# A change to a kernel

A Trainium2 kernel in Tile. Each change is traced through the code before it is run; then its result is given, and at the end why.

## The inputs

From the reference program:

~~~python
D_MODEL = 1024
BATCH = 1
SEQ = 256
DEPTH = 2
HEAD_DIM = 64
RET_HEADS = 4
FOX_HEADS = 4
RWKV_HEADS = 4
RET_W = RET_HEADS * HEAD_DIM
FOX_W = FOX_HEADS * HEAD_DIM
RWKV_W = RWKV_HEADS * HEAD_DIM
RET_CHUNK = 128
FOX_BLOCK = 128
ROPE_BASE = 10000.0
DECAY_LORA = 64
AAA_LORA = 64
GATE_LORA = 128
N_BRANCH = 3
D_FF = -(-(8 * D_MODEL) // (3 * 256)) * 256
NORM_EPS = 1e-6
RET_GN_EPS = 1e-5
RWKV_GN_EPS = 64e-5
RET_COLS = 4 * RET_W
FOX_COLS = 3 * FOX_W + FOX_HEADS
RWKV_COLS = 3 * RWKV_W + DECAY_LORA + AAA_LORA + GATE_LORA
GATE_COLS = N_BRANCH * D_MODEL
IN_COLS = RET_COLS + FOX_COLS + RWKV_COLS + GATE_COLS
kernel_name = "hybrid_retention_fox_rwkv7_gated_block"
_drawn_inputs = setup_inputs
def setup_inputs(seed: int = 0) -> dict:
    key = jax.random.key(seed)
    ks = jax.random.split(key, 32)
    f32 = jnp.float32
    nrm = lambda k, shape, s: (jax.random.normal(k, shape, f32) * s)
    L, D = DEPTH, D_MODEL
    return {
        "x": nrm(ks[0], (BATCH, SEQ, D), 1.0),
        "mix_norm": 1.0 + nrm(ks[1], (L, D), 0.02),
        "w_in": nrm(ks[2], (L, D, IN_COLS), D ** -0.5),
        "ret_gn": 1.0 + nrm(ks[3], (L, RET_W), 0.02),
        "fox_q_norm": 1.0 + nrm(ks[4], (L, HEAD_DIM), 0.02),
        "fox_k_norm": 1.0 + nrm(ks[5], (L, HEAD_DIM), 0.02),
        "fox_f_bias": 2.0 + nrm(ks[6], (L, FOX_HEADS), 0.5),
        "rwkv_mu": jax.random.uniform(ks[7], (L, RWKV_COLS), f32),
        "rwkv_w0": nrm(ks[8], (L, RWKV_W), 0.5),
        "rwkv_w2": nrm(ks[9], (L, DECAY_LORA, RWKV_W), 0.1),
        "rwkv_a0": nrm(ks[10], (L, RWKV_W), 0.1),
        "rwkv_a2": nrm(ks[11], (L, AAA_LORA, RWKV_W), 0.1),
        "rwkv_g2": nrm(ks[12], (L, GATE_LORA, RWKV_W), GATE_LORA ** -0.5),
        "rwkv_k_k": 0.85 + nrm(ks[13], (L, RWKV_W), 0.02),
        "rwkv_k_a": 1.0 + nrm(ks[14], (L, RWKV_W), 0.02),
        "rwkv_r_k": nrm(ks[15], (L, RWKV_W), 0.1),
        "rwkv_gn": 1.0 + nrm(ks[16], (L, RWKV_W), 0.02),
        "p_ret": nrm(ks[17], (L, RET_W, D), RET_W ** -0.5),
        "p_fox": nrm(ks[18], (L, FOX_W, D), FOX_W ** -0.5),
        "p_rwkv": nrm(ks[19], (L, RWKV_W, D), RWKV_W ** -0.5),
        "w_out": nrm(ks[20], (L, D, D), D ** -0.5),
        "ffn_norm": 1.0 + nrm(ks[21], (L, D), 0.02),
        "w_gate_up": nrm(ks[22], (L, D, 2 * D_FF), D ** -0.5),
        "w_down": nrm(ks[23], (L, D_FF, D), D_FF ** -0.5),
    }
def setup_inputs(seed=0):
    import zlib
    import numpy as np
    out = dict(_drawn_inputs(seed))
    spreads = {}
    factors = {'ret_gn': 6.434,
     'fox_q_norm': 8.0,
     'fox_k_norm': 8.0,
     'rwkv_k_k': 64.0,
     'rwkv_k_a': 5.611,
     'rwkv_gn': 6.255,
     'ffn_norm': 4.565}
    for name, (base, spread) in spreads.items():
        noise = np.random.default_rng([zlib.crc32(name.encode()), seed]).standard_normal(out[name].shape)
        drawn = base * np.exp(spread * noise) if base else spread * noise
        out[name] = __import__('jax').numpy.asarray(drawn.astype(out[name].dtype))
    for name, factor in factors.items():
        out[name] = (out[name] * factor).astype(out[name].dtype)
    return out
~~~

## The kernel

This version passes the check below. Parts that the changes do not touch are left out, as marked.

~~~python
from contextlib import ExitStack, nullcontext
import numpy as np
import concourse.bass as bass
import concourse.tile as tile
from concourse import mybir
F32 = mybir.dt.float32
F32R = mybir.dt.float32r
I32 = mybir.dt.int32
BF16 = mybir.dt.bfloat16
AF = mybir.ActivationFunctionType
ALU = mybir.AluOpType
AX = mybir.AxisListType
P = 128
T = 256
DM = 1024
KT = DM // P
DEPTH = 2
HD = 64
DFF = 2816
FT = DFF // P
C = 64
NC = T // C
B = 32
Q = 16
NEG = 1e30
HALF_EXP = -0.5 * float(np.exp(-0.5))
AHEAD = 3
SM = 4
PINS = set()
GUESS = 0x5F08D980
PACE = {'lg': 3, 'pm': 0, 'fox6': 0.0, 'rwkv25': 0.0, 'hp_piece': 4.0, 'hp_gemm': 0.0, 'hp_rwkv': 0.0, 'hp_fox': 0.0, 'hp_ret': 0.0, 'hp_merge': 44.0, 'hp_turn': 0.0, 'gemms0': 3.04, 'gemms1': 3.31, 'gemms2': 5.65, 'gemms3': 3.34, 'gemms4': 32.96, 'gemms5': 10.98, 'rwkv0': 10.21, 'rwkv1': 11.2, 'rwkv2': 8.93, 'rwkv3': 1.29, 'rwkv4': 4.68, 'rwkv5': 0.99, 'rwkv6': 10.9, 'rwkv7': 6.78, 'rwkv8': 3.67, 'rwkv9': 15.39, 'rwkv10': 0.0, 'rwkv11': 0.1, 'rwkv12': 0.0, 'rwkv13': 4.53, 'rwkv14': 10.11, 'rwkv15': 3.46, 'rwkv16': 46.63, 'rwkv17': 6.78, 'rwkv18': 7.88, 'rwkv19': 1.76, 'fox0': 6.98, 'fox2': 4.26, 'fox3': 4.47, 'fox4': 9.38, 'ret0': 2.57, 'ret1': 2.4, 'ret2': 16.22, 'rwkv24': 0.61, 'rwkv22': 8.91, 'rwkv23': 25.79, 'rwkv20': 4.99, 'fox5': 10.77, 'ret4': 6.18, 'ret3': 0.0}
# ... lines 32 to 59 left out
CONSTS = _consts()
C_SHAPE = {"tri": (2, T), "retmask": (4, T), "tinit": (8, Q), "smask": (2, T)}
FETCHED = ("retmask", "cos", "sin", "tinit", "smask")
C_ORDER = [k for k in CONSTS if k not in FETCHED] + list(FETCHED)
C_OFF = {}
_o = 0
for _k in C_ORDER:
    C_OFF[_k] = (_o, CONSTS[_k].shape[1])
    _o += CONSTS[_k].shape[1]
    if _k == C_ORDER[-len(FETCHED) - 1]:
        C_RES = _o
C_TOT = _o
PARAMS = [("mixg", 8), ("ffng", 8), ("mu", 8), ("w0", 2), ("a0", 2), ("kk", 2), ("ka", 2), ("rk", 2),
          ("rgn", 2), ("retgn", 2), ("fq", 1), ("fk", 1), ("fb", 4), ("w2a2", 256), ("g2", 256)]
P_OFF = {}
# ... lines 75 to 78 left out
P_TOT = _o
P_RES = P_OFF["w2a2"][0]
N_IN = 7
def pack_inputs(inp, depth=DEPTH):
    f = {k: np.asarray(v) for k, v in inp.items()}
    out = {}
    def fm(a, n):
        return a.reshape(n, P).T
    out["xt"] = np.ascontiguousarray(f["x"][0].T.reshape(KT, P, T).transpose(1, 0, 2))
    out["const"] = np.concatenate([CONSTS[k] for k in C_ORDER], 1)
    pr = []
    for l in range(depth):
        fb = np.broadcast_to(f["fox_f_bias"][l][None, :], (P, 4))
        cols = {
# ... lines 93 to 96 left out
            "fq": np.tile(f["fox_q_norm"][l], 2)[:, None], "fk": np.tile(f["fox_k_norm"][l], 2)[:, None],
            "fb": fb, "w2a2": np.concatenate([f["rwkv_w2"][l], f["rwkv_a2"][l]], 0), "g2": f["rwkv_g2"][l],
        }
        pr.append(np.concatenate([cols[k] for k, _ in PARAMS], 1))
    out["par"] = np.ascontiguousarray(np.stack(pr))
    def tiles(w, cols, nk):
        return w[:, cols].reshape(nk, P, -1, P).transpose(1, 2, 0, 3)
    R, F, W, G = 0, 1024, 1024 + 772, 1024 + 772 + 1024
# ... lines 105 to 139 left out
class Kernel:
    def __init__(self, ctx, tc, d, depth=DEPTH, debug=None):
# ... lines 142 to 145 left out
        self.cp = e(tc.tile_pool(name="cp", bufs=1))
        self.raw = e(tc.tile_pool(name="raw", bufs=3))
        self.spl = e(tc.tile_pool(name="spl", bufs=4))
        self.xp = e(tc.tile_pool(name="xp", bufs=4))
        self.ps = e(tc.tile_pool(name="ps", bufs=4, space=bass.MemoryType.PSUM))
        self.dr = e(tc.tile_pool(name="dr", bufs=1, space=bass.MemoryType.DRAM))
        self.uid, self.pend = 0, None
        zero = self.cp.tile([P, T], mybir.dt.bfloat16, name="zero")
        nc.vector.memset(zero, 0.0)
        pz = self.ps.tile([P, T], F32, tag="sm", bufs=SM, name="pz")
        for _ in range(20):
            self.mmul(pz, zero[:, 0:P], zero, start=True, stop=True)
        par = [self.cp.tile([P, P_RES], F32, name=f"par{l}") for l in range(depth)]
# ... lines 159 to 161 left out
        w = [self.raw.tile([P, 2080], F32, tag="raw", name=self.nm("raw")) for _ in range(3)]
        nc.sync.dma_start(w[0][:, 0:1024 + KT], d["x0"])
        self.first = self.halves(w[0][:, 512:1024])
        self.gain = w[0][:, 1024:1024 + KT], self.cp.tile([P, KT], F32, name="gain0")
# ... lines 166 to 171 left out
        self.par = par
        self.con = con = self.cp.tile([P, C_RES], F32, name="con")
# ... lines 174 to 182 left out
        self.sink = self.cp.tile([P, 1], F32, name="sink")
# ... lines 184 to 186 left out
    def halves(x):
        return x[:, 0:2 * T].rearrange("p (a t) -> p a t", a=2)
    def xtile(self, name):
        return self.xp.tile([P, 2, T], F32, tag="x", bufs=5, name=name)
    def pinned(self, ins):
        if self.pend in PINS:
            self.tc.keep_in_program_order(ins)
        self.pend = None
        return ins
    def mmul(self, *a, **k):
        return self.pinned(self.nc.tensor.matmul(*a, **k))
    def trans(self, *a, **k):
        return self.pinned(self.nc.tensor.transpose(*a, **k))
    def queue(self, ins, other):
        self.tc.add_manual_dep(ins.ins, other.ins.name, mybir.DependencyInfo(mybir.DependencyClass.NoSync, mybir.DependencyReason.DATA),
                               reason="order")
    def pad(self, pool, n):
        self.nc.gpsimd.memset(pool.tile([P, n], F32, tag="pad", bufs=1, name=self.nm("pad")), 0.0)
    def load_rest(self):
        self.nc.sync.dma_start(self.xt[3], self.d["xt"][:, 6:8, :])
        self.nc.sync.dma_start(self.con, self.d["const"][:, 0:C_RES])
        self.nc.sync.dma_start(self.par[0], self.d["par"][0, :, 0:P_RES])
        self.cast = self.nc.gpsimd.tensor_copy(self.identb, self.c["ident"])
        self.nc.gpsimd.tensor_copy(self.maskb, self.c["foxmask"])
        for l in range(1, self.depth):
            self.nc.sync.dma_start(self.par[l], self.d["par"][l, :, 0:P_RES])
        self.nc.sync.dma_start(self.xt[0], self.d["xt"][:, 0:2, :])
    def dc(self, k):
        o, n = C_OFF[k]
        v = self.d["const"][:, o:o + n]
        return v.rearrange("p (a b) -> p a b", a=C_SHAPE[k][0]) if k in C_SHAPE else v
    def prm(self, l, k, i=0, n=1):
        o, w = P_OFF[k]
        return self.par[l][:, o + i:o + i + n]
    def nm(self, s):
        self.uid += 1
        return f"{s}_{self.uid}"
# ... lines 224 to 253 left out
    def early(self, name):
        n = int(PACE[name])
        return self.tc.high_priority(n) if n > 0 else nullcontext()
    def piece(self):
        with self.early("hp_piece"):
            self._piece()
    def _piece(self):
        nc = self.nc
        if not self.raws:
            src, n, width, o = self.jobs.pop(0)
            if hasattr(src, "shape") and src.shape[-1] == n * width:
                raw = self.raw.tile([P, 2080], F32, tag="raw", name=self.nm("raw"))
# ... lines 266 to 273 left out
        hi = self.spl.tile([P, 1056], F32R, tag="whi", name=self.nm("whi"))
        lo = self.spl.tile([P, 1056], F32R, tag="wlo", name=self.nm("wlo"))
# ... lines 276 to 278 left out
    def block(self):
        return self.cur.pop(0)
    def refill(self, held=0):
        while len(self.ready) <= max(AHEAD - held, 0) and (self.jobs or self.raws):
            self.piece()
        self.cur = self.ready.pop(0)
        self.mid = max(1, 3 * len(self.cur) // 8)
    def mm3(self, out, w, x, first, last, late=False):
        nc = self.nc
        (wh, wl), (xh, xl) = w, x
        self.mmul(out, wh, xh, start=first, stop=False)
        if late:
            wh, wl, xh, xl = wl, wh, xl, xh
        self.mmul(out, wh, xl, start=False, stop=False)
        self.mmul(out, wl, xh, start=False, stop=last)
    def gemm_pair(self, xs, tag="mm", hook=None, at=None):
        ps = self.ps.tile([P, 2, T], F32, tag=tag, bufs=8 - SM if tag == "mm" else SM, name=self.nm("mm"))
# ... lines 296 to 306 left out
    def gemm_halves(self, xs, kcut=None, hook=None, tag="mm"):
        ps = [self.ps.tile([P, T], F32, tag=tag, bufs=8 - SM if tag == "mm" else SM, name=self.nm("mm")) for _ in range(2)]
# ... lines 309 to 320 left out
        for lo, hi in ((0, kcut), (kcut, n)):
# ... lines 322 to 327 left out
    def first_pairs(self, xs):
        ps = [self.ps.tile([P, 2, T], F32, tag=t, bufs=n, name=self.nm("mm")) for t, n in (("sm", SM), ("sm", SM), ("mm", 8 - SM), ("mm", 8 - SM))]
# ... lines 330 to 349 left out
    def gemm_quad(self, xs):
        ps = [self.ps.tile([P, 2, T], F32, tag="mm", bufs=8 - SM, name=self.nm("mm")) for _ in range(2)]
        for kk in range(KT // 2):
            for j in range(2):
                for m in range(2):
                    for k in range(2 * kk, 2 * kk + 2):
                        if not self.cur:
                            self.refill()
                        self.mm3(ps[j][:, m, :], self.block(), xs[k], k == m == 0, k == KT - 1 and m == 1)
        return ps
    @staticmethod
    def run(gen):
        while True:
            try:
                next(gen)
            except StopIteration as e:
                return e.value
    def rsqrt(self, ss, scale, eps, name, op=ALU.add):
        nc = self.nc
        shape = list(ss.shape)
        z, y, u = (self.xp.tile(shape, F32, tag=f"{t}_{name}", bufs=1, name=self.nm(t)) for t in "zyu")
# ... lines 371 to 383 left out
    def head_sums(self, sq, out):
        for t in range(2):
            for a in range(2):
                self.mmul(out[:, t, 2 * a:2 * a + 2], sq[:, a, t * P:(t + 1) * P], self.c["sel"], start=True, stop=True)
    def spread(self, y, out):
        nc = self.nc
        ex = self.t2.tile([P, 2, 4, HD], F32, tag="t2", name=self.nm("ex"))
        nc.scalar.copy(ex, y.unsqueeze(3).broadcast_to([P, 2, 4, HD]))
        for a in range(2):
            for t in range(2):
                self.trans(out[:, a, t * P:(t + 1) * P], ex[:, t, 2 * a:2 * a + 2, :].rearrange("p h d -> p (h d)"),
                                    self.c["ident"])
    def split(self, pool, src, shape, tags, engine=None):
        nc = self.nc
        hi = pool.tile(shape, F32R, tag=tags[0], name=self.nm("hi"))
        lo = pool.tile(shape, F32R, tag=tags[1], name=self.nm("lo"))
        hf = hi.bitcast(F32)
        nc.scalar.copy(hi, src)
        (engine or nc.vector).tensor_tensor(out=lo, in0=src, in1=hf, op=ALU.subtract)
        return hi, lo
    def norm_start(self, l, gname):
        self.nl, self.ng, self.xs, self.sums = l, gname, [], 0
        self.acc = self.xp.tile([P, 2, T], F32, tag="acc", bufs=1, name=self.nm("acc"))
    def norm_add(self, j, sums=True, first=False):
        nc = self.nc
        x = self.first if first else self.xt[j]
        hi = self.xp.tile([P, 2, T], F32R, tag="xh", name=self.nm("xh"))
        lo = self.xp.tile([P, 2, T], F32R, tag="xl", name=self.nm("xl"))
# ... lines 412 to 427 left out
    def norm_sum(self, j):
        nc = self.nc
        self.sums += 1
        if j == 0:
            first = self.nl == 0 and self.ng == "mixg"
            nc.scalar.activation(self.acc, self.first if first else self.xt[j], AF.Square)
        else:
            sq = self.xp.tile([P, 2, T], F32, tag="sq", bufs=1, name=self.nm("sq"))
            nc.scalar.activation(sq, self.xt[j], AF.Square)
            nc.vector.tensor_tensor(out=self.acc, in0=self.acc, in1=sq, op=ALU.add)
    def rstd(self):
# ... lines 439 to 442 left out
        tot = self.xp.tile([P, T], F32, tag="tot", bufs=1, name=self.nm("tot"))
        nc.vector.tensor_tensor(out=tot, in0=acc[:, 0, :], in1=acc[:, 1, :], op=ALU.add)
        pn = self.ps.tile([P, 2], F32, tag="sm", bufs=SM, name=self.nm("pn"))
# ... lines 446 to 449 left out
        self.dg = dg = self.xp.tile([P, T], F32, tag="tot", bufs=1, name=self.nm("dg"))
        for t in range(2):
            nc.vector.tensor_scalar(out=dg[:, t * P:(t + 1) * P], in0=self.c["ident"], scalar1=rn[:, t:t + 1], scalar2=None, op0=ALU.mult)
    def replicate(self):
        nc = self.nc
        pss = self.ps.tile([P, T], F32, tag="sm", bufs=SM, name=self.nm("pss"))
        self.mmul(pss, self.c["tri"][:, 0, P:], self.dg, start=True, stop=True)
        self.rs = self.xp.tile([P, T], F32, tag="rs", bufs=1, name=self.nm("rstd"))
        nc.scalar.copy(self.rs, pss)
    def mm3n(self, out, x, w, s, first, last):
        nc = self.nc
        (wh, wl), (xh, xl) = w, x
        self.mmul(out, xh[:, s], wh, start=first, stop=False)
        self.mmul(out, xh[:, s], wl, start=False, stop=False)
        self.mmul(out, xl[:, s], wh, start=False, stop=last)
    def gemm_n(self, width, xs, name="mv"):
        ps = [self.ps.tile([P, width], F32, tag="mm", bufs=8 - SM, name=self.nm(name)) for _ in range(2)]
        for k in range(KT):
            if not self.cur:
                self.refill()
            w = self.block()
            for t in range(2):
                self.mm3n(ps[t], xs[k], w, slice(t * P, (t + 1) * P), k == 0, k == KT - 1)
            if len(self.cur) == self.mid:
                yield
        return ps
    @staticmethod
    def parts(ps):
        return ((i, ps[i]) for i in range(2)) if isinstance(ps, list) else ((slice(0, 2), ps),)
    def bs(self, ap, o):
        return ap if isinstance(o, int) else self.b2(ap)
    def b2(self, ap):
        return ap.unsqueeze(1).broadcast_to([P, 2, T])
    def layer(self, l):
# ... lines 484 to 493 left out
        with ExitStack() as st:
            e = st.enter_context
            self.big = e(tc.tile_pool(name="big", bufs=1))
            self.pad(self.big, 24)
            self.t2 = e(tc.tile_pool(name="t2", bufs=13))
            self.sm = e(tc.tile_pool(name="sm", bufs=1))
# ... lines 500 to 527 left out
        def step(n):
            try:
                with self.early("hp_" + n):
                    clock[n] += next(run[n])
            except StopIteration:
                del run[n], clock[n]
            for m, g in self.start:
                run[m], clock[m] = g, clock["gemm"]
            self.start = []
# ... lines 537 to 541 left out
    def gemms(self, l, xs, rstd, rn):
# ... lines 543 to 545 left out
        for _ in self.fox_in(l, xs, rn, fx):
# ... lines 547 to 549 left out
        for _ in self.ret_in(l, xs, rstd, rn, rt):
# ... lines 551 to 554 left out
        def gate(b, c):
            ps = yield from self.gemm_pair(xs)
            g = gates[b, c] = self.big.tile([P, 2, T], F32, tag="gate", bufs=8, name=self.nm("gate"))
            nc.vector.tensor_tensor(out=g, in0=ps, in1=self.b2(rstd), op=ALU.mult)
            nc.scalar.activation(g, g, AF.Tanh, scale=0.5)
        def merge(bb, c):
            y = [(self.y[bb][0][:, k, :], self.y[bb][1][:, k, :]) for k in range(2)]
            ps = self.run(self.gemm_pair(y))
            g, m = gates[bb, c], gates[0, c]
            with self.early("hp_merge"):
                nc.vector.scalar_tensor_tensor(out=g, in0=g, scalar=1.0, in1=ps, op0=ALU.add, op1=ALU.mult)
                if bb:
                    nc.vector.tensor_tensor(out=m, in0=m, in1=g, op=ALU.add)
            if bb == 2:
                with self.early("hp_turn"):
                    hi, lo = self.split(self.t2, m, [P, 2, T], ("t2", "t2"))
                self.mx.extend((hi[:, i, :], lo[:, i, :]) for i in range(2))
# ... lines 572 to 591 left out
    def ffn(self, l):
        tc, nc, d = self.tc, self.nc, self.d
        xs = self.xs
        hs = []
        last = l + 1 == self.depth
        with ExitStack() as st:
            e = st.enter_context
            hp = e(tc.tile_pool(name="hp", bufs=1))
            self.pad(hp, 16)
            ft = e(tc.tile_pool(name="ft", bufs=3))
            for j in range(FT // 2):
# ... lines 603 to 610 left out
                t = ft.tile([P, 2, T], F32, tag="t", name=self.nm("t"))
# ... lines 612 to 616 left out
                h = ft.tile([P, 2, T], F32, tag="h", name=self.nm("h"))
# ... lines 618 to 623 left out
            for j in range(4):
                ps = self.gemm_halves(hs) if j == 3 else self.run(self.gemm_pair(hs))
                t = None if last else ft.tile([P, 2, T], F32, tag="t", name=self.nm("t"))
# ... lines 627 to 637 left out
    def t512(self, name, dt=F32):
        return self.t2.tile([P, 2, T], dt, tag="t2", name=self.nm(name))
    def rwkv_in(self, l, xs, rstd, first):
        nc = self.nc
        rav = self.big.tile([P, 2 * NC, 3 * C], F32, tag="q6", bufs=1, name=self.nm("rav"))
# ... lines 643 to 649 left out
        om = self.sm.tile([P, 8], F32, name="om")
        nc.gpsimd.tensor_scalar(out=om, in0=self.prm(l, "mu", 0, 8), scalar1=-1.0, scalar2=1.0, op0=ALU.mult, op1=ALU.add)
        for j in range(4):
            ps = first[j] if j < len(first) else self.run(self.gemm_pair(xs))
            pj = self.big.tile([P, 2, T + 1], F32, tag="pj", bufs=2, name=self.nm("pj"))
# ... lines 655 to 664 left out
    def ch(ap):
        return ap.rearrange("p a (c t) -> p (a c) t", t=C)
    def rwkv(self, l, rw):
        nc, c = self.nc, self.c
        r, k, v, wg, rav, lora = rw
        big, sm = self.big, self.sm
        pt = lambda n: self.ps.tile([P, 2, T], F32, tag="sm", bufs=SM, name=self.nm(n))
        ch = self.ch
        fl = lambda t: t.rearrange("p a t -> p (a t)")
        xw = sm.tile([P, T], F32, name="xw")
        nc.scalar.activation(xw[:64, :], wg[0:64, 0, :], AF.Tanh)
        sg = sm.tile([P, T], F32, name="sg")
# ... lines 677 to 680 left out
        self.pend = "pw"
        pw, pa = pt("pw"), pt("pa")
# ... lines 683 to 685 left out
        hb = sm.tile([P, 12], F32, name="hb")
# ... lines 687 to 693 left out
        self.pend = "pg"
# ... lines 695 to 705 left out
        pp = big.tile([P, 2 * NC, C + 1], F32, name="pdec")
# ... lines 707 to 716 left out
        pn = self.ps.tile([P, 2, 4], F32, tag="sm", bufs=SM, name=self.nm("pnk"))
        self.pend = "pnk"
# ... lines 719 to 722 left out
        self.pend = "pss"
# ... lines 724 to 726 left out
        bk = big.tile([P, 2 * NC, 2 * C], F32, tag="q4", bufs=7, name=self.nm("bk"))
        hs = (slice(0, 64), slice(64, P))
# ... lines 729 to 733 left out
        for h in range(2):
            nc.vector.scalar_tensor_tensor(out=bk[hs[h], :, h * C:(1 + h) * C], in0=ch(ka)[hs[h]], scalar=0.5,
                                           in1=ch(pinv)[hs[h]], op0=ALU.mult, op1=ALU.mult)
        k2 = self.t512("k2")
        for i in range(2):
            nc.scalar.activation(k2[:, i, :], ta[:, i, :], AF.Identity, scale=hb[:, 4 + i:5 + i], bias=hb[:, 6 + i:7 + i])
        nc.vector.tensor_tensor(out=k2, in0=k2, in1=k, op=ALU.mult)
        for h in range(2):
            nc.vector.tensor_tensor(out=bk[hs[h], :, (1 - h) * C:(2 - h) * C], in0=ch(k2)[hs[h]], in1=ch(pinv)[hs[h]], op=ALU.mult)
        nc.vector.tensor_tensor(out=rav[:, :, 0:C], in0=ch(r), in1=pp[:, :, 1:], op=ALU.mult)
        for h in range(2):
            nc.scalar.copy(rav[hs[h], :, (2 - h) * C:(3 - h) * C], ch(v)[hs[h]])
        rs = self.t2.tile([P, 2, NC, C], F32, tag="t2", name=self.nm("rs"))
        r4 = rav.rearrange("p (a c) x -> p a c x", a=2)
        p4 = pp.rearrange("p (a c) x -> p a c x", a=2)
        pend = p4[:, :, 0:NC - 1, C:C + 1].broadcast_to([P, 2, NC - 1, C])
        nc.vector.tensor_tensor(out=rs[:, :, 1:, :], in0=r4[:, :, 1:, 0:C], in1=pend, op=ALU.mult)
        yield PACE["rwkv5"]
# ... lines 752 to 755 left out
        self.pend = "pb"
        pb = pt("pb")
        self.mmul(fl(pb), c["bones"], fl(rkk), start=True, stop=True)
        bon = self.t512("bon")
        nc.vector.tensor_tensor(out=bon, in0=v, in1=pb, op=ALU.mult)
        yield PACE["rwkv7"]
        NU = 4 * NC
        unit = lambda a, q, h: (a * NC + q) * 2 + h
        gg = big.tile([P, NU, 3 * C], F32, name="gg")
        for a in range(2):
            self.pend = "pgm"
            pg2 = [self.ps.tile([P, NC, 2 * C], F32, tag="sm", bufs=SM, name=self.nm("pgm")) for _ in range(2)]
            for q in range(NC):
                cols = (rav[hs[0], a * NC + q, 0:2 * C],
                        rav[hs[1], a * NC + q, :].rearrange("p (x t) -> p x t", t=C)[:, 0:3:2, :])
                for h in range(2):
                    self.mmul(pg2[h][:, q, :], bk[hs[h], a * NC + q, :], cols[h], start=True, stop=True)
            for h in range(2):
                nc.vector.tensor_tensor(out=gg[:, unit(a, 0, h):unit(a + 1, 0, 0):2, C:], in0=pg2[h],
                                        in1=c["gmask"].unsqueeze(1).broadcast_to([P, NC, 2 * C]), op=ALU.mult)
        yield PACE["rwkv8"]
        NP = 2 * NC
        d1 = self.dr.tile([4, 2, NP, Q, Q], F32, name=f"d1_{l}")
        d2 = self.dr.tile([4, 2, NP, Q, Q], F32, name=f"d2_{l}")
        for h in range(2):
            for b in range(4):
                o = b * Q
                nc.sync.dma_start(d1[b, h].rearrange("u s t -> s u t"), gg[64 * h + o:64 * h + o + Q, h::2, 2 * C + o:2 * C + o + Q])
        lt = big.tile([P, Q, Q], F32, name="lt")
        for g4 in range(2):
            nc.sync.dma_start(lt[g4 * 64:(g4 + 1) * 64].rearrange("p s t -> p (s t)"), d1.rearrange("b h u s t -> (b h u) (s t)"))
        nc.gpsimd.memset(lt.rearrange("p s t -> p (s t)")[:, 0:Q * Q:Q + 1], 1.0)
        ti = big.tile([P, 8, Q], F32, name="ti")
        nc.sync.dma_start(ti, self.dc("tinit"))
        tb = big.tile([P, NP, 2, C], F32, tag="q4", bufs=7, name=self.nm("tb"))
        nc.gpsimd.memset(tb, 0.0)
        nn = self.t2.tile([P, NP, C], F32, tag="t2", name=self.nm("nn"))
        for h in range(2):
            nc.vector.tensor_tensor(out=nn[hs[h]], in0=gg[hs[h], h::2, 2 * C:],
                                    in1=c["nmask"][hs[h]].unsqueeze(1).broadcast_to([64, NP, C]), op=ALU.mult)
        idn = c["ident"]
        ma = big.tile([P, NP, 2 * C], F32, tag="q4", bufs=7, name=self.nm("ma"))
        uw = big.tile([P, NU, C], F32, tag="q4", bufs=7, name=self.nm("uw"))
        for which in range(2):
            for a in range(2):
                self.pend = "ptr"
                ptr = self.ps.tile([P, 2 * NC, 64], F32, tag="sm", bufs=SM, name=self.nm("ptr"))
                for q in range(NC):
                    src = bk[:, a * NC + q, :] if which else rav[:, a * NC + q, C:]
                    self.trans(ptr[:, 2 * q:2 * q + 2, :].rearrange("p h d -> p (h d)"), src, idn)
                if which:
                    nc.scalar.copy(gg[:, a * NP:(a + 1) * NP, 0:C], ptr)
                else:
                    mean = sm.tile([P, 2 * NC], F32, tag="mean", bufs=2, name=self.nm("mean"))
                    nc.vector.tensor_reduce(out=mean, in_=ptr, axis=AX.X, op=ALU.add)
                    for h in range(2):
                        nc.scalar.copy(ma[hs[h], a * NC:(a + 1) * NC, C:], ptr[hs[h], h::2, :])
                        o = hs[1 - h]
                        nc.vector.scalar_tensor_tensor(out=uw[o, a * NP + h:(a + 1) * NP:2, :], scalar=-1.0 / HD, in1=ptr[o, h::2, :],
                                                       in0=mean[o, h::2].unsqueeze(2).broadcast_to([64, NC, 64]),
                                                       op0=ALU.mult, op1=ALU.add)
            yield PACE["rwkv9"]
        yield PACE["rwkv10"]
        tmp = big.tile([P, 8, Q], F32, name="ttmp")
        for i in range(1, Q):
            n = i + 1
            nc.vector.tensor_tensor(out=tmp[:, :, 0:n], in0=ti[:, :, 0:n],
                                    in1=lt[:, 0:n, i].unsqueeze(1).broadcast_to([P, 8, n]), op=ALU.mult)
            nc.vector.tensor_reduce(out=ti[:, :, i], in_=tmp[:, :, 0:n], axis=AX.X, op=ALU.add)
            if i % 6 == 0:
                yield PACE["rwkv11"]
        for g4 in range(2):
            nc.sync.dma_start(d2.rearrange("b h u c j -> (b h u) c j")[:, g4 * 8:(g4 + 1) * 8, :].rearrange("q c j -> q (c j)"),
                              ti[g4 * 64:(g4 + 1) * 64].rearrange("p c j -> p (c j)"))
        for h in range(2):
            for b in range(4):
                o = b * Q
                nc.sync.dma_start(tb[64 * h + o:64 * h + o + Q, :, h, o:o + Q], d2[b, h].rearrange("u c j -> c u j"))
        yield PACE["rwkv12"]
        dn = self.t2.tile([P, NP, C], F32, tag="t2", name=self.nm("dn"))
        for h in range(2):
            nc.vector.transpose(dn[hs[h]], tb[hs[h], :, h, :])
        yield PACE["rwkv24"]
        yield PACE["rwkv25"]
        px, pm = (self.ps.tile([P, NP, C], F32, tag="sm", bufs=SM, name=self.nm(n)) for n in ("pn1", "pm"))
        self.pend = "pn1"
        for p in range(NP):
            for h in (1, 0):
                o = hs[1 - h]
                for k in range(2):
                    if k:
                        ins = self.mmul(pm[o, p, :], gg[hs[h], 2 * p + 1 - h, 2 * C:], uw[hs[h], 2 * p + 1 - h, :], start=True, stop=True,
                                        tile_position=(64 * h, 64 - 64 * h))
                    else:
                        ins = self.mmul(px[hs[h], p, :], nn[hs[h], p, :], dn[hs[h], p, :], start=True, stop=True,
                                        tile_position=(64 * h, 64 * h))
                    if p or k or not h:
                        self.tc.keep_in_program_order(ins)
        vn = self.t2.tile([P, NP, C], F32, tag="t2", name=self.nm("vn"))
        nc.scalar.copy(vn, px)
        nc.scalar.copy(ma[:, :, 0:C], pm)
        yield PACE["rwkv13"]
        self.pend = "pn2"
        px = self.ps.tile([P, NP, C], F32, tag="sm", bufs=SM, name=self.nm("pn2"))
        for p in range(NP):
            for h in range(2):
                self.mmul(px[hs[h], p, :], vn[hs[h], p, :], tb[hs[h], p, h, :], start=True, stop=True, tile_position=(64 * h, 64 * h))
        t1 = self.t2.tile([P, NP, B], F32, tag="t2", name=self.nm("t1"))
        lo, hi = (slice(0, B), slice(64, 64 + B)), (slice(B, C), slice(64 + B, P))
        for h in range(2):
            nc.vector.tensor_tensor(out=tb[hs[h], :, h, :], in0=tb[hs[h], :, h, :], in1=px[hs[h]], op=ALU.add)
            nc.vector.transpose(t1[lo[h]], tb[lo[h], :, h, 0:B])
        yield PACE["rwkv23"]
        v1 = self.t2.tile([P, NP, B], F32, tag="t2", name=self.nm("v1"))
        self.pend = "px1"
        px = self.ps.tile([P, NP, B], F32, tag="sm", bufs=SM, name=self.nm("px1"))
        for p in range(NP):
            for h in (1, 0):
                self.mmul(px[hi[h], p, :], gg[lo[h], 2 * p + h, 2 * C + B:], t1[lo[h], p, :], start=True, stop=True,
                                 tile_position=(64 * h, 64 * h + B))
        for h in range(2):
            nc.scalar.copy(v1[hi[h]], px[hi[h]])
        yield PACE["rwkv22"]
        self.pend = "px2"
        px = self.ps.tile([P, NP, B], F32, tag="sm", bufs=SM, name=self.nm("px2"))
        for p in range(NP):
            for h in (1, 0):
                self.mmul(px[lo[h], p, :], v1[hi[h], p, :], tb[hi[h], p, h, B:], start=True, stop=True,
                                 tile_position=(64 * h + B, 64 * h))
        for h in range(2):
            nc.scalar.copy(tb[lo[h], :, h, B:], px[lo[h]])
        yield PACE["rwkv14"]
        wa, pus = self.t2.tile([P, NP, C], F32, tag="t2", name=self.nm("wa")), []
        for a in range(2):
            self.pend = "pu"
            pu = self.ps.tile([P, NC, 2 * C], F32, tag="sm", bufs=SM, name=self.nm("pu"))
            for q in range(NC):
                self.mmul(pu[:, q, :], tb[:, a * NC + q].rearrange("p h t -> p (h t)"), ma[:, a * NC + q, :], start=True, stop=True)
            pus.append(pu)
            nc.scalar.copy(wa[:, a * NC:(a + 1) * NC, :], pu[:, :, C:])
        for a, pu in enumerate(pus):
            for h in range(2):
                nc.scalar.copy(uw[hs[h], a * NP + h:(a + 1) * NP:2, :], pu[hs[h], :, 0:C])
        yield PACE["rwkv15"]
        ar = big.tile([P, 2, NC, 2 * C], F32, tag="q4", bufs=7, name=self.nm("ar"))
        for a in (1, 0):
            self.pend = "par"
            pa = self.ps.tile([P, NC - 1, 2 * C], F32, tag="sm", bufs=SM, name=self.nm("par"))
            for q in range(1, NC):
                for h in range(2):
                    u = unit(a, q, h)
                    self.mmul(pa[hs[h], q - 1, :], wa[hs[h], a * NC + q, :], gg[hs[h], u, 0:2 * C], start=True, stop=True,
                                     tile_position=(h * 64, h * 64))
            nc.vector.tensor_tensor(out=ar[:, a, 1:, :], in0=pa, op=ALU.mult,
                                    in1=p4[:, a, 0:NC - 1, C:C + 1].broadcast_to([P, NC - 1, 2 * C]))
        nc.vector.tensor_tensor(out=ar[:, :, 1:, C:], in0=ar[:, :, 1:, C:], in1=rs[:, :, 1:, :], op=ALU.add)
        yield PACE["rwkv16"]
        self.pend = "pU"
        pu = self.ps.tile([P, 2, NC - 1, 64], F32, tag="sm", bufs=SM, name=self.nm("pU"))
        for q in range(NC - 1):
            for a in range(2):
                for h in range(2):
                    u = unit(a, q, h)
                    self.mmul(pu[hs[h], a, q, :], gg[:, u, 0:C], uw[:, u, :], start=q == a == 0, stop=q == NC - 2 and a == 1,
                                     tile_position=(0, h * 64))
        py = [self.ps.tile([P, 2, 2, C], F32, tag="sm", bufs=SM, name=self.nm("py")) for _ in range(2)]
        for q2 in range(NC // 2):
            for a in range(2):
                for h in range(2):
                    for e in range(2):
                        u = unit(a, 2 * q2 + e, h)
                        self.mmul(py[h][hs[e], q2, a, :], gg[:, u, C:2 * C], uw[:, u, :], start=q2 == a == 0, stop=False,
                                         tile_position=(0, e * 64))
        us = self.t2.tile([P, 2, NC - 1, 64], F32, tag="t2", name=self.nm("us"))
        nc.scalar.copy(us, pu)
        S = [us[:, :, 0, :]]
        yield PACE["rwkv17"]
        for q in range(1, NC - 1):
            self.pend = "pS"
            pS = self.ps.tile([P, 2, 64], F32, tag="sm", bufs=SM, name=self.nm("pS"))
            for a in range(2):
                for h in range(2):
                    self.mmul(pS[hs[h], a, :], ar[hs[h], a, q, 0:C], S[q - 1][hs[h], a, :], start=True, stop=True,
                              tile_position=(h * 64, h * 64))
                nc.vector.scalar_tensor_tensor(out=us[:, a, q, :], in0=S[q - 1][:, a, :], scalar=pp[:, a * NC + q - 1, C:C + 1],
                                               in1=us[:, a, q, :], op0=ALU.mult, op1=ALU.add)
            ns = sm.tile([P, 2, 64], F32, tag="S", bufs=NC - 2, name=self.nm("S"))
            nc.vector.tensor_tensor(out=ns, in0=us[:, :, q, :], in1=pS, op=ALU.add)
            S.append(ns)
            yield PACE["rwkv17"]
        self.pend = "py"
        for q2 in (1, 0):
            for a in range(2):
                for e in (1, 0):
                    for h in range(2):
                        q = 2 * q2 + e
                        if q:
                            self.mmul(py[h][hs[e], q2, a, :], ar[hs[h], a, q, C:], S[q - 1][hs[h], a, :], start=False,
                                             stop=q2 == 1 - e and a == 1, tile_position=(64 * h, e * 64))
        yield PACE["rwkv18"]
        ysq = self.t512("ysq")
# ... lines 957 to 959 left out
        pn = sm.tile([P, 2, 4], F32, name="yss")
        nc.vector.tensor_reduce(out=pn, in_=ysq, axis=AX.X, op=ALU.add)
        y = self.rsqrt(pn, 1.0 / HD, 64e-5, "rv")
        for h in range(2):
            nc.vector.tensor_tensor(out=ysq[:, :, h::2, :], in0=py[h], in1=y[:, :, h::2].unsqueeze(3).broadcast_to([P, 2, 2, HD]),
                                    op=ALU.mult)
        yield PACE["rwkv19"]
        self.pend = "pv"
# ... lines 968 to 978 left out
    def fox_in(self, l, xs, rn, got):
        nc = self.nc
        ps = yield from self.gemm_n(512, xs, "mqk")
        ss = self.sm.tile([P, 2, 8], F32, name="fss")
        for t in range(2):
            sq = self.t2.tile([P, 8, HD], F32, tag="t2", name=self.nm("fsq"))
# ... lines 985 to 991 left out
        for t in range(2):
            n = self.t2.tile([P, 8, HD], F32, tag="t2", name=self.nm("fn"))
# ... lines 994 to 998 left out
        z = self.sm.tile([P, 2, 4], F32, name="fz")
# ... lines 1000 to 1004 left out
    def fox(self, l, fx):
        nc, c = self.nc, self.c
        qk, v, z = fx
        big, sm = self.big, self.sm
        pt = lambda n, shape: self.ps.tile(shape, F32, tag="sm", bufs=SM, name=self.nm(n))
        na, lf = sm.tile([P, 2, 4], F32, name="na"), sm.tile([P, 2, P], F32, name="lf")
# ... lines 1011 to 1015 left out
        qa = big.tile([P, 4, T], F32, tag="qa", bufs=2, name=self.nm("qa"))
        ka = big.tile([P, 4, T], F32, tag="qa", bufs=2, name=self.nm("ka"))
        halves = ((slice(0, 64), 64, 96), (slice(64, P), 0, 32))
        for h, (rows, ra, rb) in enumerate(halves):
# ... lines 1020 to 1024 left out
        self.pend = "pc"
# ... lines 1026 to 1028 left out
        for h, (rows, ra, rb) in enumerate(halves):
# ... lines 1030 to 1044 left out
        pT0 = big.tile([P, 4, T], F32, tag="q4", bufs=7, name=self.nm("pT0"))
        pT1 = self.t2.tile([P, 4, P], F32, tag="t2", name=self.nm("pT1"))
        for t in range(2):
            n = P * (t + 1)
            lg = big.tile([P, 4, T], F32, tag="q4", bufs=7, name=self.nm("lg"))
            nmx = sm.tile([P, 4], F32, tag="nmx", bufs=2, name=self.nm("nmx"))
            sums = sm.tile([P, 4], F32, tag="sums", bufs=2, name=self.nm("sums"))
# ... lines 1052 to 1064 left out
            rc = sm.tile([P, 4], F32, tag="rc", bufs=2, name=self.nm("rc"))
# ... lines 1066 to 1082 left out
        self.pend = "pyf"
        py = pt("pyf", [P, 2, T])
# ... lines 1085 to 1087 left out
    def rows_out(self, py, v, p0, p1):
        for a in (1, 0):
            for first, t, q, p in ((True, 1, slice(P, T), p1), (False, 0, slice(P, T), p0), (True, 0, slice(0, P), p0)):
                for i in (1, 0):
                    h = 2 * a + i
                    self.mmul(py[i * 64:i * 64 + 64, a, q], v(t, h), p[:, h, :] if t else p[:, h, q], start=first,
                                          stop=not first or q.start == 0)
    def ret_in(self, l, xs, rstd, rn, got):
        nc = self.nc
        qk = self.big.tile([P, 4, T], F32, tag="q4", bufs=7, name=self.nm("rqk"))
# ... lines 1098 to 1101 left out
        ps = yield from self.gemm_pair(xs)
        nc.vector.tensor_tensor(out=g, in0=ps, in1=self.b2(rstd), op=ALU.mult)
        pv = yield from self.gemm_n(256, xs)
        v = self.t2.tile([P, 2, 4, 64], F32, tag="t2", name=self.nm("rv"))
# ... lines 1106 to 1108 left out
    def ret(self, l, rt):
        nc, c = self.nc, self.c
        qk, g, v = rt
        big, sm = self.big, self.sm
        fl = lambda t: t.rearrange("p a t -> p (a t)")
        b4 = lambda ap: ap.unsqueeze(1).broadcast_to([P, 4, T])
        sw = big.tile([P, 4, T], F32, tag="q4", bufs=7, name=self.nm("rsw"))
# ... lines 1116 to 1125 left out
        vm = sm.tile([P, 2, 4], F32, name="vm")
# ... lines 1127 to 1133 left out
        gh = sm.tile([P, 2], F32, name="rgh")
        nc.gpsimd.tensor_scalar(out=gh, in0=self.prm(l, "retgn", 0, 2), scalar1=0.5, scalar2=None, op0=ALU.mult)
        sc = big.tile([P, 4, T], F32, tag="q4", bufs=7, name=self.nm("rsc"))
        sc1 = self.t2.tile([P, 4, P], F32, tag="t2", name=self.nm("rsc1"))
        rmask = big.tile([P, 4, T], F32, tag="q4", bufs=7, name=self.nm("rmask"))
        nc.sync.dma_start(rmask, self.dc("retmask"))
        for a in range(2):
            self.pend = "psc"
            ps = [self.ps.tile([P, 384], F32, tag="sm", bufs=SM, name=self.nm("psc")) for _ in range(2)]
# ... lines 1143 to 1151 left out
        self.pend = "pyr"
        py = self.ps.tile([P, 2, T], F32, tag="sm", bufs=SM, name=self.nm("pyr"))
# ... lines 1154 to 1159 left out
        pn = self.ps.tile([P, 2, 4], F32, tag="sm", bufs=SM, name=self.nm("pnr"))
        self.pend = "pnr"
# ... lines 1162 to 1164 left out
        rs = self.ps.tile([P, 2, T], F32, tag="sm", bufs=SM, name=self.nm("pvr"))
        self.pend = "pvr"
# ... lines 1167 to 1172 left out
    def dbg(self, name, l, t):
        ap = self.debug.get((name, l))
        if ap is not None:
            o = self.t512("dbg")
            self.nc.vector.tensor_copy(o, t)
            self.nc.sync.dma_start(ap, o)
def build(tc, d, depth=DEPTH, debug=None):
    with ExitStack() as ctx:
        k = Kernel(ctx, tc, d, depth, debug)
        for l in range(depth):
            k.layer(l)
def kernel(**inputs):
# ... lines 1185 to 1189 left out
    for n, a in packed.items():
        arrays[f"in_{n}"] = a
        d[n] = nc.dram_tensor(f"in_{n}", a.shape, mybir.dt.from_np(a.dtype), kind="ExternalInput").ap()
    d["out"] = nc.dram_tensor("out_0_dram", (P, KT, T), F32, kind="ExternalOutput").ap()
# ... lines 1194 to 1199 left out
~~~

## The check

Each version is built for the chip and then run in the instruction-level simulator with its race detector on. The run must end, and the outputs must be finite and agree with the reference within bounds. A version can fail by a data race, a semaphore race, a deadlock, NaN or inf, wrong values, a read of memory that it has not written, or a refusal by the build. The simulator fills memory that was never written with NaN and refuses most reads of bytes that still belong to an earlier tile. Tile gives a tile its slot at its first write; tiles of one tag take their slots in the order in which the code first writes them, while other ready work may be reordered; a deadlock over slots is found when the kernel is built. The race detector takes semaphore waits and drains, with what follows from them, as order. Queue order serves between TensorE's matmuls and transposes, except in the row-tile case below; on another engine it does not order a compute instruction's write after an earlier compute instruction's read, whatever the distance. It also counts as data races, when nothing orders them, two engines on one PSUM bank and 32-partition quadrant, reads included; two matmuls from different row tiles of one tiling mode into one bank and quadrant; and two Pool instructions in which different Q7 cores both read or both write the same 16 partitions, the cores being counted from each operand's start partition. A wait on an engine's compute instruction covers its earlier compute instructions. Most reads of SBUF or PSUM bytes last written under another tensor's name are refused, padding included.

## Change 1, to the kernel above

~~~diff
--- before.py
+++ after.py
@@ -787,7 +787,7 @@
         nc.gpsimd.memset(lt.rearrange("p s t -> p (s t)")[:, 0:Q * Q:Q + 1], 1.0)
         ti = big.tile([P, 8, Q], F32, name="ti")
         nc.sync.dma_start(ti, self.dc("tinit"))
-        tb = big.tile([P, NP, 2, C], F32, tag="q4", bufs=7, name=self.nm("tb"))
+        tb = self.t2.tile([P, NP, C], F32, tag="t2", name=self.nm("tb"))
         nc.gpsimd.memset(tb, 0.0)
         nn = self.t2.tile([P, NP, C], F32, tag="t2", name=self.nm("nn"))
         for h in range(2):
@@ -830,11 +830,10 @@
         for h in range(2):
             for b in range(4):
                 o = b * Q
-                nc.sync.dma_start(tb[64 * h + o:64 * h + o + Q, :, h, o:o + Q], d2[b, h].rearrange("u c j -> c u j"))
+                nc.sync.dma_start(tb[64 * h + o:64 * h + o + Q, :, o:o + Q], d2[b, h].rearrange("u c j -> c u j"))
         yield PACE["rwkv12"]
         dn = self.t2.tile([P, NP, C], F32, tag="t2", name=self.nm("dn"))
-        for h in range(2):
-            nc.vector.transpose(dn[hs[h]], tb[hs[h], :, h, :])
+        nc.vector.transpose(dn, tb)
         yield PACE["rwkv24"]
         yield PACE["rwkv25"]
         px, pm = (self.ps.tile([P, NP, C], F32, tag="sm", bufs=SM, name=self.nm(n)) for n in ("pn1", "pm"))
@@ -855,59 +854,72 @@
         nc.scalar.copy(vn, px)
         nc.scalar.copy(ma[:, :, 0:C], pm)
         yield PACE["rwkv13"]
+        pr = slice(0, NC), slice(NC, NP)
+        turned = (slice(0, P), 0, slice(0, P)), (hs[0], 1, hs[1]), (hs[1], 1, hs[0])
         self.pend = "pn2"
         px = self.ps.tile([P, NP, C], F32, tag="sm", bufs=SM, name=self.nm("pn2"))
-        for p in range(NP):
+        for q in range(NC):
             for h in range(2):
-                self.mmul(px[hs[h], p, :], vn[hs[h], p, :], tb[hs[h], p, h, :], start=True, stop=True, tile_position=(64 * h, 64 * h))
+                for a in range(2):
+                    p = a * NC + q
+                    self.mmul(px[hs[h ^ a], p, :], vn[hs[h], p, :], tb[hs[h], p, :], start=True, stop=True, tile_position=(64 * h, 64 * (h ^ a)))
         t1 = self.t2.tile([P, NP, B], F32, tag="t2", name=self.nm("t1"))
         lo, hi = (slice(0, B), slice(64, 64 + B)), (slice(B, C), slice(64 + B, P))
+        for rows, a, src in turned:
+            nc.vector.tensor_tensor(out=tb[rows, pr[a], :], in0=tb[rows, pr[a], :], in1=px[src, pr[a], :], op=ALU.add)
         for h in range(2):
-            nc.vector.tensor_tensor(out=tb[hs[h], :, h, :], in0=tb[hs[h], :, h, :], in1=px[hs[h]], op=ALU.add)
-            nc.vector.transpose(t1[lo[h]], tb[lo[h], :, h, 0:B])
+            nc.vector.transpose(t1[lo[h]], tb[lo[h], :, 0:B])
         yield PACE["rwkv23"]
         v1 = self.t2.tile([P, NP, B], F32, tag="t2", name=self.nm("v1"))
         self.pend = "px1"
         px = self.ps.tile([P, NP, B], F32, tag="sm", bufs=SM, name=self.nm("px1"))
-        for p in range(NP):
+        for q in range(NC):
             for h in (1, 0):
-                self.mmul(px[hi[h], p, :], gg[lo[h], 2 * p + h, 2 * C + B:], t1[lo[h], p, :], start=True, stop=True,
-                                 tile_position=(64 * h, 64 * h + B))
-        for h in range(2):
-            nc.scalar.copy(v1[hi[h]], px[hi[h]])
+                for a in range(2):
+                    p = a * NC + q
+                    self.mmul(px[hi[h ^ a], p, :], gg[lo[h], 2 * p + h, 2 * C + B:], t1[lo[h], p, :], start=True, stop=True,
+                                     tile_position=(64 * h, 64 * (h ^ a) + B))
+        for a in range(2):
+            for h in range(2):
+                nc.scalar.copy(v1[hi[h], pr[a], :], px[hi[h ^ a], pr[a], :])
         yield PACE["rwkv22"]
         self.pend = "px2"
         px = self.ps.tile([P, NP, B], F32, tag="sm", bufs=SM, name=self.nm("px2"))
-        for p in range(NP):
+        for q in range(NC):
             for h in (1, 0):
-                self.mmul(px[lo[h], p, :], v1[hi[h], p, :], tb[hi[h], p, h, B:], start=True, stop=True,
-                                 tile_position=(64 * h + B, 64 * h))
-        for h in range(2):
-            nc.scalar.copy(tb[lo[h], :, h, B:], px[lo[h]])
+                for a in range(2):
+                    p = a * NC + q
+                    self.mmul(px[lo[h ^ a], p, :], v1[hi[h], p, :], tb[hi[h], p, B:], start=True, stop=True,
+                                     tile_position=(64 * h + B, 64 * (h ^ a)))
+        for a in range(2):
+            for h in range(2):
+                nc.scalar.copy(tb[lo[h], pr[a], B:], px[lo[h ^ a], pr[a], :])
         yield PACE["rwkv14"]
-        wa, pus = self.t2.tile([P, NP, C], F32, tag="t2", name=self.nm("wa")), []
+        wa = self.t2.tile([P, NP, C], F32, tag="t2", name=self.nm("wa"))
+        self.pend = "pu"
+        pus = [self.ps.tile([P, NC, 2 * C], F32, tag="sm", bufs=SM, name=self.nm("pu")) for _ in range(2)]
+        for q in range(NC):
+            for h in range(2):
+                for a in range(2):
+                    self.mmul(pus[a][hs[h ^ a], q, :], tb[hs[h], a * NC + q, :], ma[hs[h], a * NC + q, :], start=True, stop=True,
+                              tile_position=(64 * h, 64 * (h ^ a)))
+        for rows, a, src in turned:
+            nc.scalar.copy(wa[rows, pr[a], :], pus[a][src, :, C:])
         for a in range(2):
-            self.pend = "pu"
-            pu = self.ps.tile([P, NC, 2 * C], F32, tag="sm", bufs=SM, name=self.nm("pu"))
-            for q in range(NC):
-                self.mmul(pu[:, q, :], tb[:, a * NC + q].rearrange("p h t -> p (h t)"), ma[:, a * NC + q, :], start=True, stop=True)
-            pus.append(pu)
-            nc.scalar.copy(wa[:, a * NC:(a + 1) * NC, :], pu[:, :, C:])
-        for a, pu in enumerate(pus):
             for h in range(2):
-                nc.scalar.copy(uw[hs[h], a * NP + h:(a + 1) * NP:2, :], pu[hs[h], :, 0:C])
+                nc.scalar.copy(uw[hs[h], a * NP + h:(a + 1) * NP:2, :], pus[a][hs[h ^ a], :, 0:C])
         yield PACE["rwkv15"]
         ar = big.tile([P, 2, NC, 2 * C], F32, tag="q4", bufs=7, name=self.nm("ar"))
-        for a in (1, 0):
-            self.pend = "par"
-            pa = self.ps.tile([P, NC - 1, 2 * C], F32, tag="sm", bufs=SM, name=self.nm("par"))
-            for q in range(1, NC):
-                for h in range(2):
-                    u = unit(a, q, h)
-                    self.mmul(pa[hs[h], q - 1, :], wa[hs[h], a * NC + q, :], gg[hs[h], u, 0:2 * C], start=True, stop=True,
-                                     tile_position=(h * 64, h * 64))
-            nc.vector.tensor_tensor(out=ar[:, a, 1:, :], in0=pa, op=ALU.mult,
-                                    in1=p4[:, a, 0:NC - 1, C:C + 1].broadcast_to([P, NC - 1, 2 * C]))
+        self.pend = "par"
+        pas = [self.ps.tile([P, NC - 1, 2 * C], F32, tag="sm", bufs=SM, name=self.nm("par")) for _ in range(2)]
+        for q in range(1, NC):
+            for h in range(2):
+                for a in range(2):
+                    self.mmul(pas[a][hs[h ^ a], q - 1, :], wa[hs[h], a * NC + q, :], gg[hs[h], unit(a, q, h), 0:2 * C], start=True, stop=True,
+                              tile_position=(64 * h, 64 * (h ^ a)))
+        for rows, a, src in turned:
+            nc.vector.tensor_tensor(out=ar[rows, a, 1:, :], in0=pas[a][src], op=ALU.mult,
+                                    in1=p4[rows, a, 0:NC - 1, C:C + 1].broadcast_to([rows.stop - rows.start, NC - 1, 2 * C]))
         nc.vector.tensor_tensor(out=ar[:, :, 1:, C:], in0=ar[:, :, 1:, C:], in1=rs[:, :, 1:, :], op=ALU.add)
         yield PACE["rwkv16"]
         self.pend = "pU"
~~~

### Trace

1. The diff, hunk by hunk.
- `tb` moves from `big`/"q4" `[P, 8, 2, 64]` to `t2` `[P, 8, 64]`; the `h` axis goes.
- The `d2` to `tb` DMAs drop the `h` index, and `dn` becomes one 128-partition transpose.
- "pn2": loop order q, h, a; output rows `hs[h ^ a]`; `turned` undoes the swap in three adds.
- "px1", "px2": the same swap on 32-wide tiles; four ScalarE copies each.
- "pu": one 128×128 matmul per `(a, q)` becomes two 64×64 ones; both `pus` tiles are filled together.
- "par": both `pas` tiles are filled together; `ar` is written through `turned`.

2. Shapes and space. `tb` is 8·64·4 = 2048 B per partition, the size of `t512` (2·256·4), so the "t2" slot size stays. PSUM tiles: "pn2" 2048 B, "px1"/"px2" 1024 B, "pu" 4·128·4 = 2048 B, "par" 3·128·4 = 1536 B. Each fits one bank.

3. Is `tb` written before it is read? `nc.gpsimd.memset(tb, 0.0)` covers every byte under the new name. The DMAs write partitions `64h+o .. +16`, columns `o..o+16`, for o = 0, 16, 32, 48: the diagonal blocks of each head. `nc.vector.transpose(dn, tb)` works in 32×32 blocks, so partitions 0–63 and 64–127 give what the two old calls gave.

4. Values of "pn2". For a=0 the outputs land on `hs[h]`, columns p = 0..3, and `turned[0]` adds all 128 rows. For a=1, head 0 lands on `hs[1]` and head 1 on `hs[0]`, p = 4..7. `turned[1]` = `(hs[0], 1, hs[1])` adds `px[hs[1]]` into `tb[hs[0]]`, and `turned[2]` does the mirror. The heads match. The add has one SBUF and one PSUM input with different start partitions; the refusal NCC_IBIR297 compares SBUF inputs only, so one SBUF input escapes it.

5. Values of "pu". The old stationary operand was block-diagonal over `(h t)`, with zeros off the blocks, so `pu[hs[h]]` = `tb_h.T @ ma[hs[h]]`. The new matmul computes exactly that into `pus[a][hs[h ^ a]]`. `wa` reads through `turned`, `uw` reads `pus[a][hs[h ^ a], :, 0:C]`; both undo the swap. In "par", `in1=p4[rows, ...]` follows the destination head and `pas[a][src]` the swapped rows, with the broadcast sized 128 or 64. "px1" and "px2" copy from `[h ^ a]` into `[h]`. Every matmul has `start=True, stop=True`, and clearing written-bits leaves data intact, so no sum is lost. The arithmetic closes.

6. Tile positions. "pn2": row `64h` is the start of `vn[hs[h]]` and `tb[hs[h]]`, column `64(h^a)` the start of the output. "px1": operands at `lo[h]` = 0 or 64, output at 32 or 96. "px2": operands at `hi[h]` = 32 or 96, output at 0 or 64. All agree with `tile_position`.

7. PSUM slots. "pus" held two tiles at once before. `pas` now needs two "sm" slots of 4 together; both are released by the `ar` multiplies before the `yield`, and those depend on nothing allocated later.

8. "t2" slots, `bufs=13`. `tb` adds one tile, live from its memset to the "pu" matmuls. In `rwkv` it overlaps `rs`, `bon`, `nn`, `dn`, `vn`, `t1`, `v1`, among others. The holdings of `fox`, `ret`, `rwkv_in` and the interleaving in `mixers` are left out, so the total cannot be formed; a slot deadlock is possible but not shown.

9. Row tiles per bank and quadrant, "pus" and "pas". Each `a` has its own tile, hence its own bank. In `pus[0]`: rows 0 write partitions 0–63, rows 64 write 64–127. In `pus[1]`: rows 0 write 64–127, rows 64 write 0–63. Each bank and quadrant sees a single row tile, which clears these two groups.

10. The same question for "pn2", one tile `px`, one bank of 2048 B. Trip q=0 in issue order:
- h=0, a=0: row tile 0, partitions 0–63, p=0.
- h=0, a=1: row tile 0, partitions 64–127, p=4.
- h=1, a=0: row tile 64, partitions 64–127, p=0.
- h=1, a=1: row tile 64, partitions 0–63, p=4.

The second and third are neighbours on TensorE, both 64×64 tiles, from row tiles 0 and 64, into the same bank and quadrants 2 and 3. Trip q=1 opens with row tile 0 on partitions 0–63 directly after row tile 64 wrote there (p=4 then p=1). Trip q=3 repeats the pattern with p=3 and p=7. In the old loop `tile_position=(64 * h, 64 * h)` bound each quadrant to one row tile; the swap removes that.

11. Do the disjoint columns help? p=0 is bytes 0–255 and p=4 bytes 1024–1279 of the same bank. The Trainium skill, "PSUM — Partial Sum Buffer", states that a different address in the same bank and quadrant still collides, that different row tiles cannot access one bank at once, and that software must synchronise them. Disjoint columns do not remove the conflict.

12. Does any wait fall between these matmuls? All 16 read `vn` (one `nc.scalar.copy(vn, px)`) and `tb` (memset and DMAs), all produced before the first one. The waits sit at the start of the group; no matmul depends on another's output. Tile gives these matmuls queue order only among themselves, and the check refuses queue order across row tiles of one tiling mode in one bank and quadrant. `self.pend = "pn2"` does nothing since `PINS = set()`, and a pin would be program order only. A reordering by the scheduler still leaves quadrants 0–1 written by row tile 0 (p 0..3) and row tile 64 (p 4..7) without a semaphore between them.

13. Comparison with "pn1"/"pm", which also mix positions. `px` there gets `(64h, 64h)` and `pm` gets `(64h, 64−64h)`, in two separate tiles, so each bank and quadrant has one row tile. The unchanged `py[h]` accumulation likewise keys the tile on `h`. The new "pn2" is the case these avoid.

14. Remaining places. "px1": `px[hi[h ^ a]]`, quadrant 1 receives (h=0, a=0) from row 0 and (h=1, a=1) from row 64; quadrant 3 likewise. "px2": quadrant 0 receives rows 32 and 96, and so does quadrant 2. Each is a single tile, so the conflict recurs twice more. The readers of these banks are one engine per tile (VectorE for "pn2", ScalarE for the others), adding no cross-engine conflict.

15. Weighing. Values, shapes, initialisation and tile positions close. A "t2" slot deadlock would be met first, at build, but it is only possible and rests on lines left out; the growth is one tile in 13. The row-tile conflict in the "pn2" bank follows from printed lines, holds on every schedule, and is met in layer 0, ahead of "px1" and "px2". The forecast is a data race reported as a PSUM bank conflict between matmuls of row tiles 0 and 64.

Verdict before the run: it fails with a data race (chance of passing: 6 in 100).

### Result

The version failed with a data race.

~~~text
PsumBankConflict: PSUM bank conflict (core 0): PE WRITE(pn2_265_1825) and the earlier PE WRITE(pn2_265_1825) both use PSUM bank 3, partitions 64-95, and nothing orders them: the earlier instruction is PE instruction #1130 and engine PE is only synchronized with PE instructions through #1121. PSUM collision: two Tensor Engine matmuls from different row tiles (stationary operands at SBUF partitions 0 and 64, tiling mode 64x64) write the same PSUM bank quadrant (partitions 64-127 and 64-127) without ordering. The PE array runs different row tiles of one tiling mode concurrently; on trn2 this is NRT error 1004 (PSUM_COLLISION) at 4 or more fp32 columns per matmul and silently wrong sums at 1-2 columns.
Prior Instruction I-1827 :  PE Matmult out=[dt.float32@pn2_265_1825_set+33024:[[512, 64], [1, 64]]] in=[dt.float32@tb_204_1330_set+256:[[512, 64], [1, 64]], dt.float32@vn_260_1790_set+256:[[512, 64], [1, 64]]] start_tensor_calc=True stop_tensor_calc=True tile_size=(64, 64) tile_position=(0, 64) 
Current Instruction I-1828 :  PE Matmult wait:S[DMAHW2_49]>=128 out=[dt.float32@pn2_265_1825_set+32768:[[512, 64], [1, 64]]] in=[dt.float32@tb_204_1330_set+32768:[[512, 64], [1, 64]], dt.float32@vn_260_1790_set+32768:[[512, 64], [1, 64]]] start_tensor_calc=True stop_tensor_calc=True tile_size=(64, 64) tile_position=(64, 64) 
~~~

## Trying a fix

Step 10 found this: in trip q=0, I-1827 at `tile_position` (0, 64) and I-1828 at (64, 64) both write partitions 64-127 of `pn2_265_1825`, in bank 3. Step 14 names the same slip in "px1" and "px2". All three need one PSUM tile per `a`.

~~~diff
--- before.py
+++ after.py
@@ -858,14 +858,14 @@
         turned = (slice(0, P), 0, slice(0, P)), (hs[0], 1, hs[1]), (hs[1], 1, hs[0])
         self.pend = "pn2"
-        px = self.ps.tile([P, NP, C], F32, tag="sm", bufs=SM, name=self.nm("pn2"))
+        px = [self.ps.tile([P, NC, C], F32, tag="sm", bufs=SM, name=self.nm("pn2")) for _ in range(2)]
         for q in range(NC):
             for h in range(2):
                 for a in range(2):
                     p = a * NC + q
-                    self.mmul(px[hs[h ^ a], p, :], vn[hs[h], p, :], tb[hs[h], p, :], start=True, stop=True, tile_position=(64 * h, 64 * (h ^ a)))
+                    self.mmul(px[a][hs[h ^ a], q, :], vn[hs[h], p, :], tb[hs[h], p, :], start=True, stop=True, tile_position=(64 * h, 64 * (h ^ a)))
         t1 = self.t2.tile([P, NP, B], F32, tag="t2", name=self.nm("t1"))
         lo, hi = (slice(0, B), slice(64, 64 + B)), (slice(B, C), slice(64 + B, P))
         for rows, a, src in turned:
-            nc.vector.tensor_tensor(out=tb[rows, pr[a], :], in0=tb[rows, pr[a], :], in1=px[src, pr[a], :], op=ALU.add)
+            nc.vector.tensor_tensor(out=tb[rows, pr[a], :], in0=tb[rows, pr[a], :], in1=px[a][src], op=ALU.add)
         for h in range(2):
             nc.vector.transpose(t1[lo[h]], tb[lo[h], :, 0:B])
@@ -873,26 +873,26 @@
         v1 = self.t2.tile([P, NP, B], F32, tag="t2", name=self.nm("v1"))
         self.pend = "px1"
-        px = self.ps.tile([P, NP, B], F32, tag="sm", bufs=SM, name=self.nm("px1"))
+        px = [self.ps.tile([P, NC, B], F32, tag="sm", bufs=SM, name=self.nm("px1")) for _ in range(2)]
         for q in range(NC):
             for h in (1, 0):
                 for a in range(2):
                     p = a * NC + q
-                    self.mmul(px[hi[h ^ a], p, :], gg[lo[h], 2 * p + h, 2 * C + B:], t1[lo[h], p, :], start=True, stop=True,
+                    self.mmul(px[a][hi[h ^ a], q, :], gg[lo[h], 2 * p + h, 2 * C + B:], t1[lo[h], p, :], start=True, stop=True,
                                      tile_position=(64 * h, 64 * (h ^ a) + B))
         for a in range(2):
             for h in range(2):
-                nc.scalar.copy(v1[hi[h], pr[a], :], px[hi[h ^ a], pr[a], :])
+                nc.scalar.copy(v1[hi[h], pr[a], :], px[a][hi[h ^ a]])
         yield PACE["rwkv22"]
         self.pend = "px2"
-        px = self.ps.tile([P, NP, B], F32, tag="sm", bufs=SM, name=self.nm("px2"))
+        px = [self.ps.tile([P, NC, B], F32, tag="sm", bufs=SM, name=self.nm("px2")) for _ in range(2)]
         for q in range(NC):
             for h in (1, 0):
                 for a in range(2):
                     p = a * NC + q
-                    self.mmul(px[lo[h ^ a], p, :], v1[hi[h], p, :], tb[hi[h], p, B:], start=True, stop=True,
+                    self.mmul(px[a][lo[h ^ a], q, :], v1[hi[h], p, :], tb[hi[h], p, B:], start=True, stop=True,
                                      tile_position=(64 * h + B, 64 * (h ^ a)))
         for a in range(2):
             for h in range(2):
-                nc.scalar.copy(tb[lo[h], pr[a], B:], px[lo[h ^ a], pr[a], :])
+                nc.scalar.copy(tb[lo[h], pr[a], B:], px[a][lo[h ^ a]])
         yield PACE["rwkv14"]
         wa = self.t2.tile([P, NP, C], F32, tag="t2", name=self.nm("wa"))
~~~

With `a` fixed, `h ^ a` maps each row tile to its own output rows, so each quadrant of a bank has one row tile. Each group now takes two of the four "sm" slots, as "pn1" with "pm" and the `pus` pair do, and its readers come before the `yield`. The "t2" slots passed the build. What remains is a slot deadlock through left-out lines, or a later fault the run had not reached. Chance of passing: 85 in 100.

The patched version passed the check.

The run confirms that splitting "pn2", "px1" and "px2" by `a` removes the conflict; the patched version was not run on a chip. This cures the fault and puts no wait between the matmuls of a group. It gives up one more of the four "sm" slots per group. The px1 and px2 hunks were not tested alone. "All three need one PSUM tile per `a`" is too strong: one tile per `h`, as in `py[h]`, would also separate the row tiles.

## Why change 1 failed

The rule that decides the case is in the message and in the Trainium skill, "PSUM — Partial Sum Buffer": different row tiles of one tiling mode must not write one bank and quadrant without ordering. In the original kernel, `tile_position=(64 * h, 64 * h)` protected "pn2" by giving each quadrant a single row tile.

A chip would be harmed: that page gives error 1004 at 4 or more fp32 columns, and these matmuls write 64.

The trace in hindsight. Step 10 decided it, and step 11 settled that disjoint columns do not help.

Step 12 is false in "The waits sit at the start of the group": I-1828, the third matmul of trip q=0, carries `wait:S[DMAHW2_49]>=128`. It is a DMA wait and orders nothing against I-1827, so the finding stands.

Step 8 rested on left-out lines. The failing version was built and run, so no "t2" slot deadlock arose; the patched version, with two PSUM tiles per group, met no slot deadlock either. Step 14's conflicts in "px1" and "px2" were not reached by the failing run; the patch splits both groups in the same way as "pn2".

To carry over. When a change alters which output partitions a row tile writes in a PSUM tile (as `h ^ a` does), list for each PSUM tile and quadrant the row tiles that write it. Two row tiles of one tiling mode may not write one bank and quadrant unordered, whatever columns they write: separate tiles, or a wait or an explicit drain between them, cure it.
